# Attention stage: the write-back of finished output tiles on the sync engine's queue, with its place in the shared pipelined schedule

A Trainium2 kernel in raw Bass, reviewed for correctness before it was run.

## The reference

~~~python
import jax, jax.numpy as jnp
from jax import lax
import numpy as np
D_MODEL = 1024
BATCH = 1
SEQ = 1024
DEPTH = 2
GRID_W = 64
CTX_LEN = 256
HEAD_DIM = 64
Q_BLOCK = 128
WINDOW = 128
ROPE_THETA = 10000.0
RMS_EPS = 1e-6
GN_EPS = 64e-5
N_EVEN = (DEPTH + 1) // 2
N_ODD = DEPTH // 2
A_HEADS = D_MODEL // (2 * HEAD_DIM)
A_KV_HEADS = A_HEADS // 4
B_HEADS = D_MODEL // (2 * HEAD_DIM)
B_LORA = 64
A_WIDTH = A_HEADS * HEAD_DIM
A_KV_WIDTH = A_KV_HEADS * HEAD_DIM
B_WIDTH = B_HEADS * HEAD_DIM
B_PROJ = 3 * B_WIDTH + 4 * B_LORA
EVEN_IN = A_WIDTH + 2 * A_KV_WIDTH + B_PROJ + A_WIDTH + B_WIDTH
EVEN_MIX = A_WIDTH + B_WIDTH
C_HEADS = D_MODEL // HEAD_DIM
C_KV_HEADS = C_HEADS // 4
C_WIDTH = C_HEADS * HEAD_DIM
C_KV_WIDTH = C_KV_HEADS * HEAD_DIM
ODD_IN = C_WIDTH + 2 * C_KV_WIDTH + C_WIDTH
kernel_name = 'hybrid_dit_gqa_rwkv7_swa_prefix'
def _rms(x, gain):
    xf = x.astype(jnp.float32)
    xf = xf * lax.rsqrt(jnp.mean(xf * xf, axis=-1, keepdims=True) + RMS_EPS)
    return xf.astype(x.dtype) * gain
def _heads(x, n):
    return x.reshape(x.shape[:-1] + (n, HEAD_DIM))
def _axial_rope(n_tokens, dtype):
    n_rows = n_tokens // GRID_W
    t = jnp.arange(n_rows * GRID_W)
    row = (t // GRID_W).astype(jnp.float32)
    col = (t % GRID_W).astype(jnp.float32)
    axis_dim = HEAD_DIM // 2
    inv = ROPE_THETA ** (-jnp.arange(0, axis_dim, 2, dtype=jnp.float32) / axis_dim)
    ang = jnp.concatenate([row[:, None] * inv, col[:, None] * inv], axis=-1)
    return jnp.cos(ang).astype(dtype), jnp.sin(ang).astype(dtype)
def _rope(x, cos, sin):
    x1, x2 = x[..., 0::2], x[..., 1::2]
    c, s = cos[None, :, None, :], sin[None, :, None, :]
    return jnp.stack([x1 * c - x2 * s, x1 * s + x2 * c], axis=-1).reshape(x.shape)
def _dense_attention(q, k, v):
    B, T, Hq, D = q.shape
    G = k.shape[2]
    R = Hq // G
    nb = T // Q_BLOCK
    scale = HEAD_DIM ** -0.5
    qb = jnp.moveaxis(q.reshape(B, nb, Q_BLOCK, G, R, D), 1, 0)
    def block(qi):
        s = jnp.einsum('bqgrd,bsgd->bgrqs', qi, k).astype(jnp.float32) * scale
        p = jax.nn.softmax(s, axis=-1).astype(v.dtype)
        return jnp.einsum('bgrqs,bsgd->bqgrd', p, v)
    o = lax.map(block, qb)
    return jnp.moveaxis(o, 0, 1).reshape(B, T, Hq * D)
def _window_attention(q, k, v, kc, vc, sink):
    B, T, Hq, D = q.shape
    G = k.shape[2]
    R = Hq // G
    L = kc.shape[1]
    nb = T // Q_BLOCK
    band = 3 * Q_BLOCK
    scale = HEAD_DIM ** -0.5
    pad = ((0, 0), (Q_BLOCK, Q_BLOCK), (0, 0), (0, 0))
    kp, vp = jnp.pad(k, pad), jnp.pad(v, pad)
    sink_b = jnp.broadcast_to(sink.reshape(G, R, 1, 1).astype(jnp.float32), (B, G, R, Q_BLOCK, 1))
    def block(i):
        start = i * Q_BLOCK
        qi = lax.dynamic_slice_in_dim(q, start, Q_BLOCK, axis=1).reshape(B, Q_BLOCK, G, R, D)
        ki = lax.dynamic_slice_in_dim(kp, start, band, axis=1)
        vi = lax.dynamic_slice_in_dim(vp, start, band, axis=1)
        qpos = start + jnp.arange(Q_BLOCK)
        kpos = start - Q_BLOCK + jnp.arange(band)
        mask = (kpos[None, :] >= 0) & (kpos[None, :] < T) & (jnp.abs(kpos[None, :] - qpos[:, None]) <= WINDOW)
        s_loc = jnp.einsum('bqgrd,bkgd->bgrqk', qi, ki).astype(jnp.float32) * scale
        s_loc = jnp.where(mask, s_loc, -jnp.inf)
        s_ctx = jnp.einsum('bqgrd,bmgd->bgrqm', qi, kc).astype(jnp.float32) * scale
        p = jax.nn.softmax(jnp.concatenate([s_loc, s_ctx, sink_b], axis=-1), axis=-1).astype(v.dtype)
        return (jnp.einsum('bgrqk,bkgd->bqgrd', p[..., :band], vi)
                + jnp.einsum('bgrqm,bmgd->bqgrd', p[..., band:band + L], vc))
    o = lax.map(block, jnp.arange(nb))
    return jnp.moveaxis(o, 0, 1).reshape(B, T, Hq * D)
def _context_attention(q, k, v, sink):
    B, L, Hq, D = q.shape
    G = k.shape[2]
    R = Hq // G
    scale = HEAD_DIM ** -0.5
    s = jnp.einsum('blgrd,bmgd->bgrlm', q.reshape(B, L, G, R, D), k).astype(jnp.float32) * scale
    if sink is not None:
        s = jnp.concatenate([s, jnp.broadcast_to(sink.reshape(G, R, 1, 1).astype(jnp.float32), (B, G, R, L, 1))], axis=-1)
    p = jax.nn.softmax(s, axis=-1)[..., :L].astype(v.dtype)
    return jnp.einsum('bgrlm,bmgd->blgrd', p, v).reshape(B, L, Hq * D)
def _rwkv_streams(p, mu, w0, w2, a0, a2, k_k, k_a):
    B, T = p.shape[:2]
    pp = jnp.pad(p, ((0, 0), (1, 1), (0, 0)))
    p = p + mu * (0.5 * (pp[:, :-2] + pp[:, 2:]) - p)
    r, k, v, zw, za = jnp.split(p, [B_WIDTH, 2 * B_WIDTH, 3 * B_WIDTH, 3 * B_WIDTH + 2 * B_LORA], axis=-1)
    zw = zw.reshape(B, T, 2, B_LORA)
    za = za.reshape(B, T, 2, B_LORA)
    w_log = -jax.nn.softplus(-(w0[:, None, None, :] + jnp.einsum('btdr,drc->dbtc', jnp.tanh(zw), w2))) - 0.5
    decay = jnp.exp(-jnp.exp(w_log.astype(jnp.float32))).astype(p.dtype)
    a = _heads(jax.nn.sigmoid(a0[:, None, None, :] + jnp.einsum('btdr,drc->dbtc', za, a2)), B_HEADS)
    kkf = _heads(k * k_k, B_HEADS).astype(jnp.float32)
    kk = (kkf / jnp.maximum(jnp.sqrt(jnp.sum(kkf * kkf, axis=-1, keepdims=True)), 1e-12)).astype(p.dtype)
    kmod = _heads(k, B_HEADS)[None] * (1 + (a - 1) * _heads(k_a, B_HEADS))
    return _heads(r, B_HEADS), _heads(decay, B_HEADS), kk, kk[None] * a, kmod, _heads(v, B_HEADS)
def _rwkv_bidir_scan(r, decay, kk, b, kmod, v, state0):
    def time_major(x):
        return jnp.moveaxis(jnp.stack([x[0], jnp.flip(x[1], axis=1)], axis=0), 2, 0)
    def both(x):
        return jnp.broadcast_to(x[None], (2,) + x.shape)
    xs = (time_major(both(r)), time_major(decay), time_major(both(kk)),
          time_major(b), time_major(kmod), time_major(both(v)))
    def step(S, inp):
        r_t, w_t, kk_t, b_t, k_t, v_t = inp
        S = (S * w_t[..., None, :]
             - jnp.einsum('dbhvk,dbhk->dbhv', S, kk_t)[..., None] * b_t[..., None, :]
             + v_t[..., None] * k_t[..., None, :])
        return S, jnp.einsum('dbhvk,dbhk->dbhv', S, r_t)
    S, y = lax.scan(step, state0, xs)
    y = jnp.moveaxis(y, 0, 2)
    return jnp.stack([y[0], jnp.flip(y[1], axis=1)], axis=0), S
def _rwkv_readout(y, r, kmod, v, rk, gn_w, gn_b):
    yf = y.astype(jnp.float32)
    mean = jnp.mean(yf, axis=-1, keepdims=True)
    var = jnp.mean(jnp.square(yf - mean), axis=-1, keepdims=True)
    yn = ((yf - mean) * lax.rsqrt(var + GN_EPS)).astype(y.dtype) * gn_w + gn_b
    bonus = jnp.sum(r[None] * kmod * rk, axis=-1, keepdims=True) * v[None]
    o = jnp.sum(yn + bonus, axis=0)
    return o.reshape(o.shape[:2] + (B_WIDTH,))
def _even_mixer(hx, hc, cos, sin, need_ctx, w_in, w_out, qn, kn, mu, w0, w2, a0, a2, k_k, k_a, rk, gn_w, gn_b):
    cuts = np.cumsum([A_WIDTH, A_KV_WIDTH, A_KV_WIDTH, B_PROJ, A_WIDTH]).tolist()
    qx, kx, vx, bx, gax, gbx = jnp.split(hx @ w_in, cuts, axis=-1)
    qc, kc, vc, bc, gac, gbc = jnp.split(hc @ w_in, cuts, axis=-1)
    qx = _rope(_rms(_heads(qx, A_HEADS), qn), cos, sin)
    kx = _rope(_rms(_heads(kx, A_KV_HEADS), kn), cos, sin)
    kc = _rms(_heads(kc, A_KV_HEADS), kn)
    vx, vc = _heads(vx, A_KV_HEADS), _heads(vc, A_KV_HEADS)
    oa_x = _dense_attention(qx, jnp.concatenate([kx, kc], axis=1), jnp.concatenate([vx, vc], axis=1))
    gn_w, gn_b = gn_w.reshape(B_HEADS, HEAD_DIM), gn_b.reshape(B_HEADS, HEAD_DIM)
    r_c, d_c, kk_c, b_c, km_c, v_c = _rwkv_streams(bc, mu, w0, w2, a0, a2, k_k, k_a)
    r_x, d_x, kk_x, b_x, km_x, v_x = _rwkv_streams(bx, mu, w0, w2, a0, a2, k_k, k_a)
    state0 = jnp.zeros((2, hx.shape[0], B_HEADS, HEAD_DIM, HEAD_DIM), hx.dtype)
    y_c, state_c = _rwkv_bidir_scan(r_c, d_c, kk_c, b_c, km_c, v_c, state0)
    y_x, _ = _rwkv_bidir_scan(r_x, d_x, kk_x, b_x, km_x, v_x, state_c)
    ob_x = _rwkv_readout(y_x, r_x, km_x, v_x, rk, gn_w, gn_b)
    out_x = jnp.concatenate([oa_x * jax.nn.silu(gax), ob_x * jax.nn.silu(gbx)], axis=-1) @ w_out
    if not need_ctx:
        return out_x, None
    oa_c = _context_attention(_rms(_heads(qc, A_HEADS), qn), kc, vc, None)
    ob_c = _rwkv_readout(y_c, r_c, km_c, v_c, rk, gn_w, gn_b)
    out_c = jnp.concatenate([oa_c * jax.nn.silu(gac), ob_c * jax.nn.silu(gbc)], axis=-1) @ w_out
    return out_x, out_c
def _odd_mixer(hx, hc, cos, sin, need_ctx, w_in, w_out, qn, kn, sink):
    cuts = np.cumsum([C_WIDTH, C_KV_WIDTH, C_KV_WIDTH]).tolist()
    qx, kx, vx, gx = jnp.split(hx @ w_in, cuts, axis=-1)
    if need_ctx:
        qc, kc, vc, gc = jnp.split(hc @ w_in, cuts, axis=-1)
    else:
        kc, vc = jnp.split(hc @ w_in[:, C_WIDTH:C_WIDTH + 2 * C_KV_WIDTH], 2, axis=-1)
    qx = _rope(_rms(_heads(qx, C_HEADS), qn), cos, sin)
    kx = _rope(_rms(_heads(kx, C_KV_HEADS), kn), cos, sin)
    kc = _rms(_heads(kc, C_KV_HEADS), kn)
    vc = _heads(vc, C_KV_HEADS)
    ox = _window_attention(qx, kx, _heads(vx, C_KV_HEADS), kc, vc, sink)
    out_x = (ox * jax.nn.silu(gx)) @ w_out
    if not need_ctx:
        return out_x, None
    oc = _context_attention(_rms(_heads(qc, C_HEADS), qn), kc, vc, sink)
    return out_x, (oc * jax.nn.silu(gc)) @ w_out
def setup_inputs(seed: int = 0) -> dict:
    key = jax.random.key(seed)
    ks = jax.random.split(key, 27)
    f32 = jnp.float32
    D = D_MODEL
    def nrm(k, shape, s):
        return jax.random.normal(k, shape, f32) * s
    return {
        'x': nrm(ks[0], (BATCH, SEQ, D), 1.0),
        'c': nrm(ks[1], (BATCH, D), 1.0),
        'ctx': nrm(ks[2], (BATCH, CTX_LEN, D), 1.0),
        'c_ctx': nrm(ks[3], (D,), 1.0),
        'w_mod': nrm(ks[4], (DEPTH, D, 3 * D), 0.5 * D ** -0.5),
        'b_mod': nrm(ks[5], (DEPTH, 3 * D), 0.01),
        'g_pre': 1.0 + nrm(ks[6], (DEPTH, D), 0.05),
        'g_post': 1.0 + nrm(ks[7], (DEPTH, D), 0.05),
        'w_in_even': nrm(ks[8], (N_EVEN, D, EVEN_IN), D ** -0.5),
        'w_out_even': nrm(ks[9], (N_EVEN, EVEN_MIX, D), EVEN_MIX ** -0.5),
        'qn_a': 1.0 + nrm(ks[10], (N_EVEN, HEAD_DIM), 0.05),
        'kn_a': 1.0 + nrm(ks[11], (N_EVEN, HEAD_DIM), 0.05),
        'mu_b': jax.random.uniform(ks[12], (N_EVEN, B_PROJ), f32, 0.1, 0.9),
        'w0_b': nrm(ks[13], (N_EVEN, 2, B_WIDTH), 0.5),
        'w2_b': nrm(ks[14], (N_EVEN, 2, B_LORA, B_WIDTH), B_LORA ** -0.5),
        'a0_b': nrm(ks[15], (N_EVEN, 2, B_WIDTH), 0.5),
        'a2_b': nrm(ks[16], (N_EVEN, 2, B_LORA, B_WIDTH), B_LORA ** -0.5),
        'kk_b': 0.85 + nrm(ks[17], (N_EVEN, B_WIDTH), 0.05),
        'ka_b': 1.0 + nrm(ks[18], (N_EVEN, B_WIDTH), 0.05),
        'rk_b': nrm(ks[19], (N_EVEN, B_HEADS, HEAD_DIM), 0.1),
        'gn_w_b': 1.0 + nrm(ks[20], (N_EVEN, B_WIDTH), 0.05),
        'gn_b_b': nrm(ks[21], (N_EVEN, B_WIDTH), 0.01),
        'w_in_odd': nrm(ks[22], (N_ODD, D, ODD_IN), D ** -0.5),
        'w_out_odd': nrm(ks[23], (N_ODD, C_WIDTH, D), C_WIDTH ** -0.5),
        'qn_c': 1.0 + nrm(ks[24], (N_ODD, HEAD_DIM), 0.05),
        'kn_c': 1.0 + nrm(ks[25], (N_ODD, HEAD_DIM), 0.05),
        'sink_c': nrm(ks[26], (N_ODD, C_HEADS), 0.5),
    }
def reference(x, c, ctx, c_ctx, w_mod, b_mod, g_pre, g_post, w_in_even, w_out_even, qn_a, kn_a,
              mu_b, w0_b, w2_b, a0_b, a2_b, kk_b, ka_b, rk_b, gn_w_b, gn_b_b,
              w_in_odd, w_out_odd, qn_c, kn_c, sink_c):
    cos, sin = _axial_rope(x.shape[1], x.dtype)
    for l in range(DEPTH):
        need_ctx = l < DEPTH - 1
        mod_x = jax.nn.silu(c) @ w_mod[l] + b_mod[l]
        mod_c = jax.nn.silu(c_ctx) @ w_mod[l] + b_mod[l]
        sh_x, sc_x, gt_x = jnp.split(mod_x[:, None, :], 3, axis=-1)
        sh_c, sc_c, gt_c = jnp.split(mod_c, 3, axis=-1)
        hx = _rms(x, g_pre[l]) * (1 + sc_x) + sh_x
        hc = _rms(ctx, g_pre[l]) * (1 + sc_c) + sh_c
        if l % 2 == 0:
            i = l // 2
            yx, yc = _even_mixer(hx, hc, cos, sin, need_ctx, w_in_even[i], w_out_even[i], qn_a[i], kn_a[i],
                                 mu_b[i], w0_b[i], w2_b[i], a0_b[i], a2_b[i], kk_b[i], ka_b[i], rk_b[i],
                                 gn_w_b[i], gn_b_b[i])
        else:
            j = l // 2
            yx, yc = _odd_mixer(hx, hc, cos, sin, need_ctx, w_in_odd[j], w_out_odd[j], qn_c[j], kn_c[j], sink_c[j])
        x = x + gt_x * _rms(yx, g_post[l])
        if need_ctx:
            ctx = ctx + gt_c * _rms(yc, g_post[l])
    return x
_drawn_inputs = setup_inputs
def setup_inputs(seed=0):
    import zlib
    import numpy as np
    out = dict(_drawn_inputs(seed))
    spreads = {}
    factors = {'g_post': 2.842,
     'qn_a': 8.0,
     'kn_a': 8.0,
     'kk_b': 6.764,
     'ka_b': 2.721,
     'gn_w_b': 4.337,
     'gn_b_b': 8.0,
     'qn_c': 8.0,
     'kn_c': 8.0,
     'sink_c': 8.0}
    for name, (base, spread) in spreads.items():
        noise = np.random.default_rng([zlib.crc32(name.encode()), seed]).standard_normal(out[name].shape)
        drawn = base * np.exp(spread * noise) if base else spread * noise
        out[name] = __import__('jax').numpy.asarray(drawn.astype(out[name].dtype))
    for name, factor in factors.items():
        out[name] = (out[name] * factor).astype(out[name].dtype)
    return out
~~~

## The kernel before

This version deadlocked:

~~~text
DeadlockException: Deadlock detected!
simulate(): machine quiescent with 28 timeline(s) still parked — deadlock:
  core 0 I-17841: parked on SemWait { wait: SyncWait { sync_type: semaphore, id: 146, ant_name: Some("dense_out_done0"), wait_mode: sem_ge_reg, wait_value: None, wait_reg: Some("SP_tmp_7618") }, receive_overhead_ns: 0 }
  core 0 I-17867: parked on DeviceAcquire { device: Engine { engine: DVE, component: WAIT_STAGE }, role: OTHER, parts: DeviceParts { mask: 65535, mode: 0 } }
  core 0 I-7726: parked on SemWait { wait: SyncWait { sync_type: semaphore, id: 158, ant_name: Some("dense_expd1"), wait_mode: sem_ge_reg, wait_value: None, wait_reg: Some("Pool_tmp_7723") }, receive_overhead_ns: 8 }
  core 0 I-8112: parked on SemWait { wait: SyncWait { sync_type: semaphore, id: 155, ant_name: Some("dense_turned_in1"), wait_mode: sem_ge_reg, wait_value: None, wait_reg: Some("Activation_tmp_8109") }, receive_overhead_ns: 4 }
  core 0 I-8712: parked on SemWait { wait: SyncWait { sync_type: semaphore, id: 150, ant_name: Some("dense_stored0"), wait_mode: sem_ge_reg, wait_value: None, wait_reg: Some("DVE_tmp_8709") }, receive_overhead_ns: 7 }
  core 0 I-9331: parked on DeviceAcquire { device: Engine { engine: PE, component: WAIT_STAGE }, role: OTHER, parts: DeviceParts { mask: 65535, mode: 0 } }
[cut]
~~~

Parts that the change does not touch are left out, as marked.

~~~python
from contextlib import ExitStack
import numpy as np
import concourse.bass as bass
from concourse import mybir
F32 = mybir.dt.float32
F32R = mybir.dt.float32r
ALU = mybir.AluOpType
ACT = mybir.ActivationFunctionType
AX = mybir.AxisListType.X
AXS = mybir.AxisListType.XY
P = 128
D = 1024
SEQ = 1024
CTX = 256
TOK = SEQ + CTX
NT = TOK // P
NTX = SEQ // P
NTC = CTX // P
KC = D // P
HD = 64
GRID_W = 64
WINDOW = 128
EPS = 1e-6
GN_EPS = 64e-5
AH, AKV = 8, 2
CH, CKV = 16, 4
BW = 512
PAIRS = BW // P
CHUNK = 64
NCH = TOK // CHUNK
BPROJ = 1792
NFC = BPROJ // P
LEVELS = 5
R = 4
SCALE = HD ** -0.5
DECAY = float(np.exp(-0.5))
NEG = -1e30
BLK = 256
C_ID = 0
C_ONES = C_ID + P
C_GRAM = C_ONES + P
C_LEV = C_GRAM + 2 * 2 * P
C_SUM = C_LEV + (LEVELS + 1) * P
C_SEL = C_SUM + HD
C_ALL = C_SEL + PAIRS * 8
# ... lines 46 to 77 left out
class Stage:
    def __init__(self, nc, name):
        self.nc, self.name, self.stack, self.signals = nc, name, ExitStack(), []
    def sb(self, name, shape, dt=F32):
        return self.stack.enter_context(self.nc.sbuf_tensor(f"{self.name}_{name}", shape, dt))
    def ps(self, name, shape):
        return self.stack.enter_context(self.nc.psum_tensor(f"{self.name}_{name}", shape, F32))
    def sem(self, name):
        self.signals.append(self.nc.alloc_semaphore(f"{self.name}_{name}"))
# ... lines 87 to 109 left out
def at(i):
    return bass.ds(i, 1)
def rows(ap, i, n=P):
    return ap[bass.ds(i * n, n)]
def modulation(nc, l, c, c_ctx, w_mod, b_mod, mod):
    NB = 3 * D // 512
    with Stage(nc, f"mod{l}") as st:
# ... lines 117 to 120 left out
        bias = st.sb("bias", [2, 3 * D])
        res = st.sb("res", [2, 3 * D])
        acc = [st.ps(f"acc{s}", [P, 512]) for s in range(2)]
        loaded, sig, silu, stored = st.sems("loaded", "sig", "silu", "stored")
        w_in, summed, added = (st.sems(f"{n}0", f"{n}1") for n in ("w_in", "summed", "added"))
        with nc.Block() as block:
            @block.sync
            def _(sp):
# ... lines 129 to 133 left out
                wv = w_mod[l].rearrange("(k p) n -> p k n", p=P)
                def load(i, s, b):
                    sp.wait_ge(summed[s], i)
                    sp.dma_start(w[:, s], wv[:, :, bass.ds(b * 512, 512)]).then_inc(w_in[s], 16)
                two_slots(sp, NB, load)
                for s in range(2):
                    sp.wait_ge(added[s], NB // 2)
                sp.dma_start(mod[l], res[:]).then_inc(stored, 16)
                sp.wait_ge(stored, 16)
            @block.scalar
# ... lines 144 to 147 left out
            def _(dve):
# ... lines 149 to 151 left out
                def add(i, s, b):
                    dve.wait_ge(summed[s], i + 1)
                    cols = bass.ds(b * 512, 512)
                    dve.tensor_tensor(res[:, cols], acc[s][0:2, :], bias[:, cols], ALU.add).then_inc(added[s], 1)
                two_slots(dve, NB, add)
            @block.tensor
# ... lines 158 to 166 left out
def normed_input(nc, l, src_x, src_ctx, g_pre, mod, consts, hi, lo):
    with Stage(nc, f"norm{l}") as st:
# ... lines 169 to 186 left out
        with nc.Block() as block:
            @block.sync
            def _(sp):
# ... lines 190 to 195 left out
                def part(src, n, done):
                    def load(i, s, t):
                        sp.wait_ge(normed[s], i + done)
                        sp.dma_start(x[:, s], rows(src, t)).then_inc(x_in[s], 16)
                    two_slots(sp, n, load)
                part(src_x, NTX, 0)
                part(src_ctx, NTC, NTX // 2)
# ... lines 203 to 257 left out
def project(nc, name, w, first, blocks, tiles, tile0, hi, lo, out):
    NBK = 4
    with Stage(nc, name) as st:
        raw = st.sb("raw", [P, 2, KC, BLK])
        whi = st.sb("whi", [P, 2, KC, BLK], F32R)
        wlo = st.sb("wlo", [P, 2, KC, BLK], F32R)
        res = st.sb("res", [P, 2, tiles, BLK])
        acc = [st.ps(f"acc{b}", [P, BLK * 2]) for b in range(NBK)]
        w_in, high, low, summed, moved, stored = (
# ... lines 267 to 269 left out
        with nc.Block() as block:
            @block.sync
            def _(sp):
                def load(i, s, b):
                    sp.wait_ge(low[s], i)
                    sp.dma_start(raw[:, s], wv[:, :, bass.ds(b * BLK + first, BLK)]).then_inc(w_in[s], 16)
                two_slots(sp, blocks, load)
            @block.scalar
            def _(act):
                def step(i, s, b):
                    act.wait_ge(stored[s], i * 16)
                    for t in range(tiles):
                        act.wait_ge(summed[s], i * tiles + t + 1)
                        act.activation(res[:, s, t, :], acc[t % NBK][:, 0:BLK], ACT.Copy).then_inc(moved[s], 1)
                    act.wait_ge(moved[s], i * tiles + tiles)
                    act.dma_start(ov[:, tile0:tile0 + tiles, bass.ds(b * BLK, BLK)], res[:, s]).then_inc(stored[s], 16)
                two_slots(act, blocks, step)
                for s in range(2):
# ... lines 288 to 299 left out
            def _(pe):
                def step(i, s, b):
                    pe.wait_ge(low[s], i + 1)
                    for t in range(tiles):
# ... lines 304 to 307 left out
                        else:
                            pe.wait_ge(moved[0], i * tiles + (tiles - 1 - t) // NBK * NBK + t + 1)
                        tok = slice((tile0 + t) * P, (tile0 + t + 1) * P)
                        split_products(
                            pe, acc[t % NBK][:, 0:BLK], lambda k: hi[:, k, tok], lambda k: lo[:, k, tok],
                            lambda k: whi[:, s, k, :], lambda k: wlo[:, s, k, :]).then_inc(summed[s], 1)
                two_slots(pe, blocks, step)
def shifted_streams(nc, w, mu, hi, lo, rkvz):
    FIRST = 768
    SEGS = ((0, 512, 1), (512, 512, 513), (SEQ, CTX, SEQ + 3))
    PW = TOK + 4
    with Stage(nc, "streams") as st:
# ... lines 320 to 334 left out
        with nc.Block() as block:
            @block.sync
            def _(sp):
                with nc.allow_non_contiguous_dma(reason="one column of 1792 values"):
                    sp.dma_start(mus[:], mu.rearrange("(c p) -> p c", p=P)).then_inc(loaded, 16)
                def load(i, s, b):
                    sp.wait_ge(low[s], i)
                    sp.dma_start(raw[:, s], wv[:, :, bass.ds(b * P + FIRST, P)]).then_inc(w_in[s], 16)
                two_slots(sp, NFC, load)
            @block.scalar
            def _(act):
# ... lines 346 to 404 left out
def decayed_streams(nc, rkvz, w0, w2, a0, a2, k_k, k_a, r_k, consts, streams, wcs, vtok, bonus):
    SPANS = ((0, 512), (512, 512), (1024, 256))
    with Stage(nc, "decay") as st:
# ... lines 408 to 436 left out
        S = {n: st.sem(n) for n in names}
        with nc.Block() as block:
            @block.sync
            def _(sp):
# ... lines 441 to 444 left out
                with nc.allow_non_contiguous_dma(reason="columns of 512 values"):
# ... lines 446 to 448 left out
                    for dst, src in ((kkc, k_k), (kac, k_a), (rkc, r_k)):
                        sp.dma_start(dst[:], src.rearrange("(c p) -> p c", p=P)).then_inc(loaded, 16)
                def load(i, s, b):
                    sp.wait_ge(S["bon_done"], i * 2)
                    cols = bass.ds(b * P, P)
                    sp.dma_start(w2s[:, s], w2.rearrange("d r n -> (d r) n")[:, cols]).then_inc(rkv_in[s], 16)
                    sp.dma_start(a2s[:, s], a2.rearrange("d r n -> (d r) n")[:, cols]).then_inc(rkv_in[s], 16)
                    for n in range(3):
                        sp.dma_start(rkv[:, s, n], rkvz[at(b + n * PAIRS)].rearrange("a p n -> (a p) n")
                                     ).then_inc(rkv_in[s], 16)
                two_slots(sp, PAIRS, load)
            @block.scalar
            def _(act):
# ... lines 462 to 603 left out
def chunked_scan(nc, streams, wcs, vtok, consts, ydir):
    STEPS = 20
    with Stage(nc, "scan") as st:
# ... lines 607 to 611 left out
        G = range(2)
        L = [st.sb(f"L{g}", [P, 2, 4, P]) for g in G]
        V = [st.sb(f"V{g}", [P, 2, P]) for g in G]
        RI = [st.sb(f"RI{g}", [P, 4, P]) for g in G]
        U = [st.sb(f"U{g}", [P, 4, 2, P]) for g in G]
        LL = [st.sb(f"LL{g}", [P, 4, 2, P]) for g in G]
        AV = [st.sb(f"AV{g}", [P, 4, P]) for g in G]
        off = [st.sb(f"off{g}", [P, 4, LEVELS, P]) for g in G]
        X = [st.sb(f"X{g}", [P, 4, P]) for g in G]
        XT = [st.sb(f"XT{g}", [P, 4, P]) for g in G]
# ... lines 622 to 624 left out
        EQ = [st.sb(f"EQ{g}", [P, 4, P]) for g in G]
        Y = [st.sb(f"Y{g}", [P, 4, HD]) for g in G]
# ... lines 627 to 889 left out
def heads(nc, name, src, nh, gain, rope, consts, parts, qst=None, kst=None, vst=None, pad=0):
    keys = kst is not None
    W = nh * HD
    NG = 1 if keys else nh // R
    with Stage(nc, name) as st:
# ... lines 895 to 925 left out
        with nc.Block() as block:
            @block.sync
            def _(sp):
                sp.dma_start(ident[:], consts[:, C_ID:C_ID + P]).then_inc(loaded, 16)
                sp.dma_start(gains[:], gain.rearrange("(a n) -> a n", a=1).to_broadcast([P, HD])).then_inc(loaded, 16)
                def load(i, s, t):
                    sp.wait_ge(rotated[s], i * 2)
                    sp.wait_ge(sind[s], i)
                    sp.wait_ge(cosd[s], i)
                    if keys:
                        sp.wait_ge(v_lo[s], i)
                    sp.dma_start(x[:, s], rows(src, t)).then_inc(x_in[s], 16)
                    sp.dma_start(cs[:, s], rows(rope, t)).then_inc(x_in[s], 16)
                tiles(sp, load)
            @block.scalar
            def _(act):
# ... lines 942 to 1023 left out
                    dve.wait_ge(gained[s], i + 1)
                    dve.tensor_tensor(xc[:, s].rearrange("p (h a b) -> p h a b", h=nh, b=2),
                                      xn[:, s].rearrange("p (h a b) -> p h a b", h=nh, b=2),
                                      cs[:, s, 0][:, None, :, None].to_broadcast([P, nh, 32, 2]), ALU.mult).then_inc(cosd[s], 1)
                    dve.wait_ge(cosd[s], i + 1)
                    dve.wait_ge(sind[s], i + 1)
                    if NG == 1:
                        dve.wait_ge(turned[s], i)
                    else:
                        dve.wait_ge(turned[1], i * NG)
                    c2, s2 = (z[:, s].rearrange("p (h a b) -> p b h a", h=nh, b=2) for z in (xc, xs))
                    dve.tensor_tensor(xr[:, s, :, 0, 0::2], c2[:, 0], s2[:, 1], ALU.subtract).then_inc(rotated[s], 1)
                    dve.tensor_tensor(xr[:, s, :, 0, 1::2], s2[:, 0], c2[:, 1], ALU.add).then_inc(rotated[s], 1)
                    for g in range(NG):
                        n, b = uses(i, s, g)
                        dve.wait_ge(high[b], n + 1)
                        if keys:
                            dve.tensor_tensor(hl[b][:, 1, 0:nh], bank[b][:, 0:nh, :], hl[b][:, 0, 0:nh].bitcast(F32),
                                              ALU.subtract).then_inc(low[b], 1)
                        else:
                            dve.tensor_tensor(hl[b][HD:P, 0], bank[b][HD:P], hl[b][HD:P, 0].bitcast(F32),
                                              ALU.subtract).then_inc(low[b], 1)
                tiles(dve, step)
            @block.tensor
            def _(pe):
                pe.wait_ge(loaded, 32)
                def step(i, s, t):
                    pe.wait_ge(twice[s], i + 1)
                    for g in range(NG):
                        n, b = uses(i, s, g)
                        pe.wait_ge(low[b], n)
                        for r in range(nh if keys else R):
                            h = g * R + r
                            last = pe.transpose(bank[b][:, r, :],
                                                xr[:, s, h].rearrange("p a d -> p (a d)"), ident[:])
                        last.then_inc(turned[b], 1)
                tiles(pe, step)
def attention(nc, name, qst, kst, vst, consts, orows, ngroups, tile0, count, spans, mask=None, sink=None):
    window = mask is not None
    nk = 5 * P if window else sum(n for _, n in spans)
    nkt = nk // P
    pieces = ((0, nk // 2, 0), (nk // 2, nk // 2, 1)) if window else [
        (b * 512, min(512, nk - b * 512), b) for b in range((nk + 511) // 512)]
    nbank = len(pieces)
    ctx_col = 2 * P + SEQ
    UN = 4
    turns = count * ngroups // UN
    NB = 3
    bank_of = [kt % NB for kt in range(nkt)]
    if nkt % NB == 1:
        bank_of[-1] = 1
    uses = [bank_of.count(b) for b in range(NB)]
    nth = [bank_of[:kt].count(bank_of[kt]) for kt in range(nkt)]
    OUT = R * HD
    with Stage(nc, name) as st:
        ident = st.sb("ident", [P, P])
        summer = st.sb("summer", [P, HD])
        ones = st.sb("ones", [P, P])
        ones_r = st.sb("ones_r", [P, P], F32R)
        nkv = UN if window else ngroups
        K = st.sb("K", [P, nkv, 2, nk], F32R)
        V = st.sb("V", [P, nkv, nkt, P], F32R)
        Q = st.sb("Q", [P, UN, R * P], F32R)
        p = st.sb("p", [P, NB, R * P])
        p_hi = st.sb("p_hi", [P, NB, R * P], F32R)
        p_lo = st.sb("p_lo", [P, NB, R * P], F32R)
        gathered = st.sb("gathered", [P, UN, R * P])
        top = st.sb("top", [P, UN, R])
        ntop = st.sb("ntop", [P, UN, R], F32R)
        shift = st.sb("shift", [P, UN, R * P], F32R)
        osum = st.sb("osum", [P, R * P])
        rinv = st.sb("rinv", [P, UN, R])
        res = st.sb("res", [P, UN, R, HD])
        if window:
            masks = st.sb("masks", [P, NTX, 5 * P], F32R)
            masks_raw = st.sb("masks_raw", [P, NTX, 5 * P])
            eye = st.sb("eye", [P, P], F32R)
            sinks = st.sb("sinks", [P, ngroups * R])
            sinks_up = st.sb("sinks_up", [P, ngroups * R])
            nsinks_up = st.sb("nsinks_up", [P, ngroups * R])
            sd = st.sb("sd", [P, UN, R])
            se = st.sb("se", [P, UN, R])
            den = st.sb("den", [P, UN, R])
        score = st.ps("score", [P, nbank, 512])
        turned = [st.ps(f"turned{b}", [P, R * P]) for b in range(NB)]
        osc = st.ps("osc", [P, R * P])
        outb = st.ps("outb", [P, 512])
        loaded, rounded, sinked, scored, topped, o_read = st.sems("loaded", "rounded", "sinked", "scored", "topped", "o_read")
        q_in, k_in, v_in, ntopped, shifted, sink_d, sink_e, fin, denned, inverted, out_done, stored = (
            st.sems(*(f"{n}{u}" for u in range(UN))) for n in (
                "q_in", "k_in", "v_in", "ntopped", "shifted", "sink_d", "sink_e", "fin", "denned", "inverted",
                "out_done", "stored"))
        turned_in, expd, low, added, pv_done = (
            st.sems(*(f"{n}{b}" for b in range(NB))) for n in ("turned_in", "expd", "low", "added", "pv_done"))
        NCONST = 5 if window else 3
        def tile_of(i, u):
            return i * (UN // ngroups) + u // ngroups, u % ngroups
        def number(i, u, kt):
            return (i * UN + u) * uses[bank_of[kt]] + nth[kt]
        def before(eng, sems, i, u):
            if u:
                eng.wait_ge(sems[u - 1], i + 1)
            else:
                eng.wait_ge(sems[UN - 1], i)
        def plus(i, u, n):
            return (i, u + n) if u + n < UN else (i + 1, u + n - UN)
        def nothing(*a):
            pass
        def schedule(eng, load=nothing, start=nothing, turn=nothing, keys=nothing, meet=nothing, finish=nothing):
            def body(i, last):
                for u in range(UN):
                    if not (last and u + 2 >= UN):
                        load(*plus(i, u, 2))
                    ahead = not (last and u + 1 == UN)
                    heads_left = list(range(R)) if ahead else []
                    for kt in range(nkt):
                        while heads_left and heads_left[0] * (nkt - 2) // R <= kt:
                            start(*plus(i, u, 1), heads_left.pop(0))
                        if kt == nkt - 2 and ahead:
                            turn(*plus(i, u, 1))
                        if kt + 2 < nkt:
                            keys(i, u, kt + 2)
                        elif ahead:
                            keys(*plus(i, u, 1), kt + 2 - nkt)
                        meet(i, u, kt)
                    finish(i, u)
            load(0, 0)
            load(0, 1)
            for r in range(R):
                start(0, 0, r)
            turn(0, 0)
            keys(0, 0, 0)
            keys(0, 0, 1)
            if turns > 1:
                loop(eng, turns - 1, lambda i: body(i, False))
            body(turns - 1, True)
        with nc.Block() as block:
            @block.sync
            def _(sp):
                sp.dma_start(ident[:], consts[:, C_ID:C_ID + P]).then_inc(loaded, 16)
                sp.dma_start(summer[:], consts[:, C_SUM:C_SUM + HD]).then_inc(loaded, 16)
                sp.dma_start(ones[:], consts[0:1, C_ALL:C_ALL + P].to_broadcast([P, P])).then_inc(loaded, 16)
                def load(i, u):
                    tile, g = tile_of(i, u)
                    sp.wait_ge(out_done[u], i)
                    sp.dma_start(Q[:, u].bitcast(F32), qst[at(tile + tile0), g].rearrange("a p n -> (a p) n")
                                 ).then_inc(q_in[u], 16)
                    if window:
                        for col, n, to in ((bass.ds(tile * P, 3 * P), 3, 0), (slice(ctx_col, ctx_col + CTX), 2, 3)):
                            sp.dma_start(K[:, u, :, to * P:(to + n) * P].bitcast(F32), kst[:, g, :, col].rearrange("a p n -> p a n")
                                         ).then_inc(k_in[u], 16)
                            sp.dma_start(V[:, u, to:to + n].bitcast(F32), vst[col, g, :].rearrange("(t p) n -> p t n", p=P)
                                         ).then_inc(v_in[u], 16)
                    elif u < ngroups and isinstance(i, int) and i == 0:
                        to = 0
                        for col, n in spans:
                            sp.dma_start(K[:, g, :, to:to + n].bitcast(F32), kst[:, g, :, col:col + n].rearrange("a p n -> p a n")
                                         ).then_inc(k_in[g], 16)
                            sp.dma_start(V[:, g, to // P:(to + n) // P, :].bitcast(F32),
                                         vst[col:col + n, g, :].rearrange("(t p) n -> p t n", p=P)).then_inc(v_in[g], 16)
                            to += n
                if window:
                    sp.dma_start(masks_raw[:], mask.rearrange("i p n -> p i n")).then_inc(loaded, 16)
                    sp.dma_start(sinks[:], sink.rearrange("(a n) -> a n", a=1).to_broadcast([P, ngroups * R])
                                 ).then_inc(loaded, 16)
                schedule(sp, load=load)
            @block.gpsimd
            def _(pool):
                pool.wait_ge(loaded, 16 * NCONST)
                pool.tensor_copy(ones_r[:], ones[:]).then_inc(rounded, 1)
                if window:
                    pool.tensor_copy(eye[:], ident[:]).then_inc(rounded, 1)
                    pool.tensor_copy(masks[:], masks_raw[:]).then_inc(rounded, 1)
                def keys(i, u, kt):
                    b = bank_of[kt]
                    pool.wait_ge(expd[b], number(i, u, kt) + 1)
                    if kt == 0:
                        pool.wait_ge(fin[u], i)
                        pool.tensor_copy(gathered[:, u], p[:, b]).then_inc(added[b], 1)
                    else:
                        pool.wait_ge(added[bank_of[kt - 1]], number(i, u, kt - 1) + 1)
                        pool.tensor_tensor(gathered[:, u], gathered[:, u], p[:, b], ALU.add).then_inc(added[b], 1)
                schedule(pool, keys=keys)
            @block.scalar
            def _(act):
                def turn(i, u):
                    if window:
                        act.wait_ge(sink_d[u], i + 1)
                        act.activation(se[:, u], sd[:, u], ACT.Exp, scale=SCALE).then_inc(sink_e[u], 1)
                def keys(i, u, kt):
                    b = bank_of[kt]
                    n = number(i, u, kt)
                    act.wait_ge(turned_in[b], n + 1)
                    act.wait_ge(pv_done[b], n)
                    act.activation(p_hi[:, b], turned[b][:], ACT.Exp, scale=SCALE)
                    act.wait_ge(low[b], n)
                    act.wait_ge(added[b], n)
                    act.activation(p[:, b], turned[b][:], ACT.Exp, scale=SCALE).then_inc(expd[b], 1)
                def finish(i, u):
                    tile, g = tile_of(i, u)
                    b = bank_of[-1]
                    act.wait_ge(pv_done[b], number(i, u, nkt - 1) + 1)
                    before(act, fin, i, u)
                    act.activation(osum[:], osc[:], ACT.Copy).then_inc(o_read, 1)
                schedule(act, turn=turn, keys=keys, finish=finish)
            @block.vector
            def _(dve):
                dve.wait_ge(loaded, 16 * NCONST)
                if window:
                    dve.tensor_scalar(sinks_up[:], sinks[:], 1.0 / SCALE, None, ALU.mult).then_inc(sinked, 1)
                    dve.tensor_scalar(nsinks_up[:], sinks[:], -1.0 / SCALE, None, ALU.mult).then_inc(sinked, 1)
                    dve.wait_ge(sinked, 2)
                def start(i, u, r):
                    dve.wait_ge(scored, (i * UN + u) * R + r + 1)
                    dve.wait_ge(ntopped[u], i)
                    src = score[:, :, 0:pieces[0][1]] if window else score[:].rearrange("p b n -> p (b n)")[:, 0:nk]
                    dve.tensor_reduce(top[:, u, r:r + 1], src, AXS if window else AX, ALU.max).then_inc(topped, 1)
                def turn(i, u):
                    tile, g = tile_of(i, u)
                    dve.wait_ge(topped, (i * UN + u) * R + R)
                    dve.wait_ge(out_done[u], i)
                    dve.wait_ge(shifted[u], i)
                    if window:
                        dve.scalar_tensor_tensor(ntop[:, u], top[:, u], -1.0, nsinks_up[:, g * R:g * R + R], ALU.mult, ALU.min
                                                 ).then_inc(ntopped[u], 1)
                    else:
                        dve.tensor_scalar(ntop[:, u], top[:, u], -1.0, None, ALU.mult).then_inc(ntopped[u], 1)
                    dve.wait_ge(ntopped[u], i + 1)
                    if window:
                        dve.wait_ge(sink_e[u], i)
                        dve.tensor_tensor(sd[:, u], ntop[:, u].bitcast(F32), sinks_up[:, g * R:g * R + R], ALU.add
                                          ).then_inc(sink_d[u], 1)
                    dve.tensor_tensor(shift[:, u].rearrange("p (r n) -> p r n", r=R), ident[:, None, :].to_broadcast([P, R, P]),
                                      ntop[:, u, :, None].bitcast(F32).to_broadcast([P, R, P]), ALU.mult).then_inc(shifted[u], 1)
                def keys(i, u, kt):
                    b = bank_of[kt]
                    n = number(i, u, kt)
                    dve.wait_ge(expd[b], n + 1)
                    dve.wait_ge(pv_done[b], n)
                    dve.tensor_tensor(p_lo[:, b], p[:, b], p_hi[:, b].bitcast(F32), ALU.subtract).then_inc(low[b], 1)
                def finish(i, u):
                    dve.wait_ge(fin[u], i + 1)
                    sums = outb[:, OUT:OUT + R]
                    if window:
                        dve.wait_ge(sink_e[u], i + 1)
                        dve.tensor_tensor(den[:, u], sums, se[:, u], ALU.add).then_inc(denned[u], 1)
                        dve.wait_ge(denned[u], i + 1)
                        sums = den[:, u]
                    dve.reciprocal(rinv[:, u], sums).then_inc(inverted[u], 1)
                    dve.wait_ge(inverted[u], i + 1)
                    dve.wait_ge(stored[u], i * 16)
                    dve.tensor_tensor(res[:, u], outb[:, 0:OUT].rearrange("p (r d) -> p r d", r=R),
                                      rinv[:, u, :, None].to_broadcast([P, R, HD]), ALU.mult).then_inc(out_done[u], 1)
                schedule(dve, start=start, turn=turn, keys=keys, finish=finish)
            @block.tensor
            def _(pe):
                pe.wait_ge(loaded, 16 * NCONST)
                pe.wait_ge(rounded, 3 if window else 1)
                def start(i, u, r):
                    tile, g = tile_of(i, u)
                    kv = u if window else g
                    if r == 0:
                        pe.wait_ge(q_in[u], i * 16 + 16)
                        pe.wait_ge(k_in[kv], i * 32 + 32 if window else 16 * len(spans))
                    pe.wait_ge(topped, (i * UN + u) * R + r)
                    for off, w, bk in pieces:
                        masked = min(w, 3 * P - off) if window else 0
                        last = pe.matmul(score[:, bk, 0:w], Q[:, u, r * P:(r + 1) * P], K[:, kv, 0, off:off + w],
                                         start=True, stop=not masked)
                        if masked:
                            last = pe.matmul(score[:, bk, 0:masked], eye[:],
                                             masks[:, at(tile), off:off + masked].rearrange("p a n -> p (a n)"),
                                             start=False, stop=True)
                    last.then_inc(scored, 1)
                def keys(i, u, kt):
                    tile, g = tile_of(i, u)
                    kv = u if window else g
                    b = bank_of[kt]
                    if kt == 0:
                        pe.wait_ge(shifted[u], i + 1)
                    pe.wait_ge(expd[b], number(i, u, kt))
                    cols = slice(kt * P, (kt + 1) * P)
                    pe.matmul(turned[b][:], K[:, kv, 0, cols], Q[:, u], start=True, stop=False)
                    pe.matmul(turned[b][:], K[:, kv, 1, cols], Q[:, u], start=False, stop=False)
                    if window and kt in (0, 2):
                        pe.matmul(turned[b][:].rearrange("p (r n) -> p r n", r=R), eye[:],
                                  masks[:, at(tile), (3 + kt // 2) * P:(4 + kt // 2) * P].to_broadcast([P, R, P]), start=False, stop=False)
                    pe.matmul(turned[b][:], ones_r[:], shift[:, u], start=False, stop=True).then_inc(turned_in[b], 1)
                def meet(i, u, kt):
                    tile, g = tile_of(i, u)
                    kv = u if window else g
                    b = bank_of[kt]
                    if kt == 0:
                        pe.wait_ge(v_in[kv], i * 32 + 32 if window else 16 * len(spans))
                        pe.wait_ge(o_read, i * UN + u)
                    pe.wait_ge(low[b], number(i, u, kt) + 1)
                    pe.matmul(osc[:], V[:, kv, kt, :], p_hi[:, b], start=(kt == 0), stop=False)
                    pe.matmul(osc[:], V[:, kv, kt, :], p_lo[:, b], start=False, stop=(kt == nkt - 1)).then_inc(pv_done[b], 1)
                def finish(i, u):
                    pe.wait_ge(o_read, i * UN + u + 1)
                    pe.wait_ge(added[bank_of[-1]], number(i, u, nkt - 1) + 1)
                    before(pe, out_done, i, u)
                    for r in range(R):
                        pe.matmul(outb[:, r * HD:(r + 1) * HD], osum[:, r * P:(r + 1) * P], summer[:], start=True, stop=True)
                    for r in range(R):
                        last = pe.matmul(outb[:, OUT + r:OUT + r + 1], gathered[:, u, r * P:(r + 1) * P], ones[:, 0:1],
                                         start=True, stop=True)
                    last.then_inc(fin[u], 1)
                schedule(pe, start=start, keys=keys, meet=meet, finish=finish)
def gated(nc, name, orows, gates, parts, consts, hi, lo, rwkv=None):
    nh = 2 * BW // HD
    OW = BW if rwkv else D
    with Stage(nc, name) as st:
        ident = st.sb("ident", [P, P])
        o = st.sb("o", [P, 2, D])
        ga = st.sb("ga", [P, 2, D])
        sg = st.sb("sg", [P, D])
        prod = st.sb("prod", [P, 2, D])
        if rwkv:
            ydir, vtok, bonus, gn_w, gn_b = rwkv
            sel = st.sb("sel", [P, PAIRS, 8])
            gw = st.sb("gw", [P, BW])
            gb = st.sb("gb", [P, BW])
            y = st.sb("y", [P, 2, 2 * BW])
            v = st.sb("v", [P, 2, BW])
            bo = st.sb("bo", [P, 2, PAIRS, P])
            sq = st.sb("sq", [P, 2 * BW])
            mean, var, rt, rstd = (st.sb(n, [P, nh]) for n in ("mean", "var", "rt", "rstd"))
            bsum = st.sb("bsum", [P, 8])
            bank_b = st.ps("bank_b", [P, 512])
        tr = [[st.ps(f"tr{s}{b}", [P, 4, P]) for b in range(2)] for s in range(2)]
# ... lines 1355 to 1357 left out
        S = {n: st.sems(f"{n}0", f"{n}1") for n in names}
        NCONST = 4 if rwkv else 1
# ... lines 1360 to 1365 left out
        with nc.Block() as block:
            @block.sync
            def _(sp):
                sp.dma_start(ident[:], consts[:, C_ID:C_ID + P]).then_inc(loaded, 16)
                if rwkv:
                    sp.dma_start(sel[:].rearrange("p a b -> p (a b)"), consts[:, C_SEL:C_ALL]).then_inc(loaded, 16)
                    sp.dma_start(gw[:], gn_w.rearrange("(a n) -> a n", a=1).to_broadcast([P, BW])).then_inc(loaded, 16)
                    sp.dma_start(gb[:], gn_b.rearrange("(a n) -> a n", a=1).to_broadcast([P, BW])).then_inc(loaded, 16)
                def load(i, s, t):
                    sp.wait_ge(S["gated"][s], i)
                    sp.dma_start(ga[:, s], rows(gates, t)).then_inc(S["o_in"][s], 16)
                    sp.dma_start(o[:, s, 0:OW], rows(orows, t)).then_inc(S["o_in"][s], 16)
                    if rwkv:
                        sp.wait_ge(S["bon_in"][s], i)
                        for d in range(2):
                            sp.dma_start(y[:, s, d * BW:(d + 1) * BW], rows(ydir[d], t)).then_inc(S["y_in"][s], 16)
                        sp.dma_start(v[:, s], rows(vtok, t)).then_inc(S["y_in"][s], 16)
                        sp.dma_start(bo[:, s], bonus[:, :, bass.ds(t * P, P)].rearrange("q p n -> p q n")
                                     ).then_inc(S["y_in"][s], 16)
                tiles(sp, load)
            @block.scalar
            def _(act):
# ... lines 1388 to 1463 left out
def residual(nc, name, l, yrows, src_x, src_ctx, g_post, mod, dst_x, dst_ctx):
    with Stage(nc, name) as st:
# ... lines 1466 to 1470 left out
        ss, ms, rt, rstd = (st.sb(n, [P, 2, 1]) for n in ("ss", "ms", "rt", "rstd"))
        res = st.sb("res", [P, 2, D])
        loaded, gained = st.sems("loaded", "gained")
        y_in, squared, meaned, rooted, inverted, scaled, added, stored = (
# ... lines 1475 to 1482 left out
        with nc.Block() as block:
            @block.sync
            def _(sp):
                for r in range(2):
                    sp.dma_start(gt[:, r], mod[l, r:r + 1, 2 * D:3 * D].to_broadcast([P, D])).then_inc(loaded, 16)
                sp.dma_start(gp[:], g_post[l:l + 1, :].to_broadcast([P, D])).then_inc(loaded, 16)
                def load(i, s, t, src, dst, first, which):
                    sp.wait_ge(added[s], i)
                    sp.dma_start(y[:, s], rows(yrows, t + first)).then_inc(y_in[s], 16)
                    sp.dma_start(x[:, s], rows(src, t)).then_inc(y_in[s], 16)
                tiles(sp, load)
            @block.scalar
            def _(act):
                def step(i, s, t, src, dst, first, which):
# ... lines 1497 to 1501 left out
                    act.wait_ge(added[s], i + 1)
                    act.dma_start(rows(dst, t), res[:, s]).then_inc(stored[s], 16)
                tiles(act, step)
                for s in range(2):
                    act.wait_ge(stored[s], sum(p[2] for p in parts) // 2 * 16)
            @block.vector
            def _(dve):
# ... lines 1509 to 1512 left out
                def step(i, s, t, src, dst, first, which):
# ... lines 1514 to 1518 left out
                    dve.wait_ge(stored[s], i * 16)
                    dve.scalar_tensor_tensor(res[:, s], y[:, s], rstd[:, s], gt[:, which], ALU.mult, ALU.mult
                                             ).then_inc(scaled[s], 1)
                    dve.wait_ge(scaled[s], i + 1)
                    dve.tensor_tensor(res[:, s], res[:, s], x[:, s], ALU.add).then_inc(added[s], 1)
                tiles(dve, step)
def zero_pads(nc, kst, vst):
# ... lines 1526 to 1540 left out
def hybrid_layers(nc, a, out):
    def scratch(name, *shape):
        return nc.dram_tensor(name, shape, F32).ap()
# ... lines 1544 to 1553 left out
    PT = TOK + 2 * P
# ... lines 1555 to 1558 left out
    QC, GA = AH * HD, 768 + BPROJ
# ... lines 1560 to 1562 left out
    def halves():
        return (nc.sbuf_tensor(f"{n}{nc.next_id()}", [P, KC, TOK], F32R) for n in ("hi", "lo"))
# ... lines 1565 to 1599 left out
INPUTS = ("x", "c", "ctx", "c_ctx", "w_mod", "b_mod", "g_pre", "g_post", "w_in_even", "w_out_even", "qn_a", "kn_a",
          "mu_b", "w0_b", "w2_b", "a0_b", "a2_b", "kk_b", "ka_b", "rk_b", "gn_w_b", "gn_b_b",
          "w_in_odd", "w_out_odd", "qn_c", "kn_c", "sink_c")
def kernel(**inputs):
# ... lines 1604 to 1611 left out
    for name, v in arrays.items():
        feeds[f"in_{name}"] = v
        args[name] = nc.dram_tensor(f"in_{name}", v.shape, _mybir.dt.from_np(v.dtype), kind="ExternalInput").ap()
    out = nc.dram_tensor("out", (1, SEQ, D), F32, kind="ExternalOutput").ap()
# ... lines 1616 to 1619 left out
~~~

## The change

The attention stage normalises each unit's output into `res[:, u]` and has to store it to `orows` in DRAM. The sync engine now takes a `finish` step in the common `schedule`: it waits for the unit's `out_done`, sends the tile out and signals `stored[u]`, which lets the vector engine reuse that slot a turn later. After the last turn the sync engine waits for every store, so that later stages read complete rows.

~~~diff
--- before.py
+++ after.py
@@ -1185,9 +1185,16 @@
                 if window:
                     sp.dma_start(masks_raw[:], mask.rearrange("i p n -> p i n")).then_inc(loaded, 16)
                     sp.dma_start(sinks[:], sink.rearrange("(a n) -> a n", a=1).to_broadcast([P, ngroups * R])
                                  ).then_inc(loaded, 16)
-                schedule(sp, load=load)
+                def finish(i, u):
+                    tile, g = tile_of(i, u)
+                    sp.wait_ge(out_done[u], i + 1)
+                    sp.dma_start(rows(orows, tile + tile0)[:, g * R * HD:(g + 1) * R * HD],
+                                 res[:, u].rearrange("p r d -> p (r d)")).then_inc(stored[u], 16)
+                schedule(sp, load=load, finish=finish)
+                for u in range(UN):
+                    sp.wait_ge(stored[u], turns * 16)
             @block.gpsimd
             def _(pool):
                 pool.wait_ge(loaded, 16 * NCONST)
                 pool.tensor_copy(ones_r[:], ones[:]).then_inc(rounded, 1)
~~~

## The check

The check is the build for the chip, then a run in the instruction-level simulator with its race detector on. The run must end, and the outputs must be finite and agree with the reference within bounds. The ways it can end:

A. it passes
B. a data race: two accesses to the same memory (SBUF, PSUM or DRAM) that nothing orders, a PSUM bank conflict among them
C. a semaphore race: a wait that different increments can meet, or an increment or clear that is not ordered with a wait and can change what the wait sees
D. deadlock or hang: instructions wait on each other for ever, whether the build finds the cycle, the simulator stops, or the run times out
E. NaN or inf turns up in an output or on the way
F. wrong values: finite, but they differ from the reference by more than the check allows
G. a read of memory that was never written or still holds another tile's data, or an access out of bounds
H. the build refuses the kernel: no space, an operand or instruction that the hardware rules do not allow, or a check of the builder such as low-precision accumulation
I. the chip stops the program with an error

## The review, before the run

**Old failure.** Vector `finish` waits `dve.wait_ge(stored[u], i * 16)`, and nothing in the old stage incremented `stored`. The first non-trivial wait is (i=1, u=0), for 16. The rest of the dump follows from that one block:
- The tensor engine stops at `start(1,2,1)` for lack of `topped`.
- Scalar then waits on `turned_in1` and Pool on `expd1`.
- Sync stops at `load(2,0)`, which needs `out_done0` at 2.

No second blocker is needed to explain it.

**Counts.** Dense has 8·2/4 = 4 turns, window has 8·4/4 = 8, and a two-tile context call has 1. Each turn adds 16 to each `stored[u]`. The vector wait at turn i needs i·16, which is exactly the earlier stores. The tail `sp.wait_ge(stored[u], turns * 16)` is met exactly, also for one turn. One store per `stored[u]` is in flight, because `out_done[u]` = i+1 comes only after `stored[u]` ≥ 16·i. No partial DMA increments can mix.

**`res[:, u]`.** Vector writes it and the DMA reads it. The read follows `sp.wait_ge(out_done[u], i + 1)`, and the rewrite follows `stored[u]`. Ordered both ways.

**New blocking on sync (least trusted).** Sync now waits for unit u before it issues the load of u+3. The order is `load(0,0)`, `load(0,1)`, `load(0,2)`, `finish(0,0)`, `load(0,3)`, `finish(0,1)`, `load(1,0)`. Completing unit u runs ahead only into `start`, `turn` and the first two `keys` of u+1, whose load was issued before `finish` of u−1. No cycle. `load(i+1,0)` waits `out_done[0]` ≥ i+1, which `finish(i,0)` has already seen. The last body skips the loads for u = 2 and 3.

**Q, K, V reuse.** Loads wait `out_done[u]` ≥ i, which follows `fin[u]`, which follows all of that unit's matmuls. Dense K and V load once in the prologue, guarded by `isinstance(i, int) and i == 0`.

**Banks and p buffers.**
- Dense `bank_of` is 0,1,2,0,1,2,0,1,2,1, with uses 3,4,3. Window is 0,1,2,0,1, with uses 2,2,1. Context is 0,1, with uses 1,1,0.
- Key tiles run two ahead. Tensor rewrites `turned[b]` after `expd[b]` ≥ n. Scalar rewrites `p_hi` after `pv_done[b]`, and `p` after `low[b]` and `added[b]`. Vector rewrites `p_lo` after `pv_done[b]`.
- At dense tile 9, `keys(9)` precedes `meet(7)` on the same bank. It needs only `expd` of tile 7, so it does not lock.
- With nkt = 2, all starts and `turn` fall at kt = 0, before the next `keys`. That order holds on every engine.

**Other PSUM and sums.** `score` is rewritten only after `topped`, `osc` after `o_read`, `outb` after the previous `out_done`, `osum` after the previous `fin`, and `gathered` after its own `fin`. Dense uses 3+3+1+1 = 8 banks and window uses 7.

**Window extras.** `se` and `sd` are paired by `sink_d` and `sink_e`. `NCONST` is 5, matching its five constant loads, and `rounded` reaches 3.

**Shape and destination.** `res[:, u]` flattens to [128, 256]. Columns `g * R * HD:(g + 1) * R * HD` end at 512 for two groups and 1024 for four. Both sides are F32 with 1 KiB runs, so no cast is needed on the sync queue; the Trainium skill page "DMA: Bandwidth & Descriptors" reserves casting for GpSimd. The row offset uses the same kind of dynamic expression as the Q load. No memory or semaphore is added.

**Cross-stage.** The sync tail holds the block open until every byte of `orows` has landed, so the gated stage reads complete rows.

**Numerics.** The arithmetic is unchanged. The shift is rounded before use and applied to both numerator and sum.

The remaining doubt is code the stopped run never reached: window attention and the later stages.

A 88%, B 3%, C 1%, D 3%, E 1%, F 2%, G 1%, H 1%, I 0%

Forecast: A

## The result

The version passed the check.

## Why

**What the earlier run decides.** In the old stage, vector `finish` waits on `dve.wait_ge(stored[u], i * 16)` before the final multiply into `res[:, u]`. No line of that stage incremented `stored`. At i = 0 the wait asks for 0 and passes; at i = 1, u = 0 it asks for 16. The dump shows this waiter: `ant_name: Some("dense_stored0")` with `wait_reg: Some("DVE_tmp_8709")`. It had no holder, because the increment was missing.

The other printed waits follow (the dump names no semaphore for the tensor engine's park, so its place is worked out from the code):
- Sync, at the later `load(2,0)`, needs `out_done[0]` at 2, and the stopped vector step would have raised it.
- The tensor engine passes `start(1,2,0)`, since `topped` is 24. It stops at `start(1,2,1)`, which needs 25.
- Key tile 4 of unit (1,1), on bank 1, is then never written. Scalar parks on `dense_turned_in1` and Pool on `dense_expd1`.

The dump is cut, but the passing run shows that no second lock was left.

**Counts.** Sync `finish` adds 16 to `stored[u]` once per turn. Vector at turn i needs i·16, which is exactly the stores of the earlier turns. The tail needs `turns * 16`, exactly the total.

**`res[:, u]`.** The DMA reads after `sp.wait_ge(out_done[u], i + 1)`. The next multiply writes after `stored[u]` has reached i·16. A wait for `i` in place of `i + 1` would have let the DMA read the tile before it was written (not run).

**One store per semaphore.** `out_done[u]` reaches i + 1 only after `stored[u]` has reached 16·i, so two stores never fill one count together. The Trainium skill page "DMA: Bandwidth & Descriptors" says that two DMAs in flight on one semaphore can meet a wait before the first has landed. One `stored` for all four units would have invited that (not run).

**The new wait on sync.** Sync now stands still in `finish(i, u)` until unit u is done. The tensor engine issues `start` for u+1 inside unit u's key loop, before its own `finish(i, u)`. Those starts need `q_in` of u+1. The call `load(*plus(i, u, 2))` issues that load one unit earlier, ahead of sync's `finish` of u−1, so it never stands behind the wait it feeds.

With a lead of one and `finish` placed before the load, the order would close. Sync would wait for `out_done[u]`, and the load feeding `start` of u+1 would be behind that wait. The tensor engine would wait at that `start`, with its `finish(i, u)` behind it (not run).

**Loads.** `sp.wait_ge(out_done[u], i)` still guards `Q`, and `K` and `V` in the window form. Before `load(i+1, u)`, sync has already met the same count in `finish(i, u)`, so the new step adds no cycle there.

**End of stage.** Waiting for all four `stored[u]` keeps the sync program alive until the last rows have landed. The gated stage's `rows(orows, t)` therefore reads finished data, provided that the end of a block holds back the next stage's engines, which the printed code does not show. What would happen without the tail is not run.

**What is not settled.** The dump stops in the dense stage, and the calls to `attention` are left out above. The pass covers the later stages only as a whole. It gives no margin against the error bounds.

## On a chip

No chip run is shown. The ordering of the stores rests on full counts of 16, the point at which all of a DMA's data has landed. The skill page "ScalarE: Activation LUTs" reports `exp` on the chip up to 165 ULP off, and nothing shown says whether the simulator models that or how much room the check's bounds leave.

## The review in hindsight

The review forecast A and was right. Two steps decided it. The first traced the waits that the dump names, and the tensor engine's place, back to one missing increment, so that "No second blocker is needed to explain it." This mattered because adding the store would not have helped if another lock lay behind it. The second wrote out sync's new order, "`load(0,0)`, `load(0,1)`, `load(0,2)`, `finish(0,0)`", and checked that the load for u+1 comes before the wait on u−1. That was the one place where the repair could have made a new cycle.

The counts were closed with numbers, i·16 per turn and `turns * 16` at the end, and with the argument that only one store per semaphore is in flight. The turn counts for the dense, window and context calls rest on call lines that are left out above, so they were inferred there. The pass agrees with them but does not print them.

The remaining doubt, code the stopped run never reached, was fairly stated. No real flaw shows.

## What to carry to other kernels

When a deadlock dump has many parked engines, look first for a waited semaphore that no line increments, then check that every other park follows from it. When the missing producer is added to an engine that also issues loads, write out that engine's new order and check that each load the new wait itself depends on comes before it. Match increments to waits for every turn and for the tail, and check that no wait for one DMA can be met by another DMA in flight on the same semaphore.
